# A change to a kernel

A Trainium2 kernel in raw Bass. Each change is traced through the code before it is run; then its result is given, and at the end why.

## The inputs

From the reference program:

~~~python
D_MODEL = 1024
BATCH = 1
SEQ = 512
DEPTH = 2
DEC_BATCH = 1
DEC_SEQ = 32
PAST_LEN = 1024
CHUNK = 64
Q_BLOCK = 128
MLA_HEADS = 8
MLA_D_NOPE = 64
MLA_D_ROPE = 32
MLA_D_V = 64
MLA_Q_RANK = 256
MLA_KV_RANK = 256
MLA_SCALE = (MLA_D_NOPE + MLA_D_ROPE) ** -0.5
ROPE_THETA = 10000.0
MASK_VALUE = -1e30
HG_HEADS = 4
HG_DK = 128
HG_DV = 128
LB_TINY = 1e-30
CM_CHUNK = 128
CM_GROUPS = 4
CM_WIDTH = 512
CM_GROUP_DIM = CM_WIDTH // CM_GROUPS
D_FF = -(-8 * D_MODEL // (3 * 256)) * 256
ALPHA = (2 * DEPTH) ** 0.25
BETA = (8 * DEPTH) ** -0.25
EPS = 1e-5
SPLIT_SIZES = (MLA_Q_RANK, MLA_KV_RANK, MLA_D_ROPE,
               HG_HEADS * HG_DK, HG_HEADS * HG_DK, HG_HEADS * HG_DV, HG_HEADS * HG_DV,
               CM_WIDTH, CM_WIDTH, D_MODEL, D_MODEL, D_MODEL)
D_IN = sum(SPLIT_SIZES)
kernel_name = "hybrid_mla_hgrn2_chunkmlp_stream_step"
~~~

The reference program's inputs, by name, type and shape:

~~~text
x_prompt: float32 [1, 512, 1024]
x_sample: float32 [1, 32, 1024]
cache_mla_ckv: float32 [2, 1, 1024, 256]
cache_mla_krope: float32 [2, 1, 1024, 32]
state_hgrn: float32 [2, 1, 4, 128, 128]
emb_ln_g: float32 [1024]
emb_ln_b: float32 [1024]
w_in: float32 [2, 1024, 6688]
q_norm_g: float32 [2, 256]
w_uq: float32 [2, 256, 768]
w_uk: float32 [2, 256, 8, 64]
kv_norm_g: float32 [2, 256]
w_uv: float32 [2, 256, 8, 64]
hg_lb: float32 [2, 512]
hg_norm_g: float32 [2, 4, 128]
cm_ln_g: float32 [2, 512]
cm_ln_b: float32 [2, 512]
cm_ws: float32 [2, 4, 128, 128]
cm_bs: float32 [2, 4, 128]
w_pa: float32 [2, 512, 1024]
w_pb: float32 [2, 512, 1024]
w_pc: float32 [2, 512, 1024]
w_o: float32 [2, 1024, 1024]
ln1_g: float32 [2, 1024]
ln1_b: float32 [2, 1024]
w_up: float32 [2, 1024, 5632]
w_down: float32 [2, 2816, 1024]
ln2_g: float32 [2, 1024]
ln2_b: float32 [2, 1024]
~~~

## The kernel

This version passes the check below. Parts that the changes do not touch are left out, as marked.

~~~python
from contextlib import ExitStack
import itertools
import numpy as np
import concourse.bass as bass
from concourse import mybir
F32 = mybir.dt.float32
F32R = mybir.dt.float32r
BF16 = mybir.dt.bfloat16
U8 = mybir.dt.uint8
ALU = mybir.AluOpType
ACT = mybir.ActivationFunctionType
AX = mybir.AxisListType
P = 128
DEPTH, D = 2, 1024
NP, NS = 512, 32
T = NP + NS
HALF = T // 2
PAST = 1024
KD = D // P
QR, KVR, ROPE, NOPE, HEADS, DV = 256, 256, 32, 64, 8, 64
QD = NOPE + ROPE
# ... lines 22 to 28 left out
POOL_LO = (1, 3, 5)
LEVELS = [1, 2, 4, 8, 16, 32, 64]
C_CKV, C_KR, C_HQ = QR, QR + KVR, QR + KVR + ROPE
C_HF, C_HI, C_HG, C_CU, C_CV, C_GATE = (C_HQ + 512 * i for i in range(1, 7))
# ... lines 33 to 38 stand in the diff
    units = [(0, None, 0)]
    for r in range(4):
        units += [(None, 2 * r, 0), (None, 2 * r, 1), (None, 2 * r + 1, 0)]
        units += [(r + 1, None, 0)] if r < 3 else []
        units += [(None, 2 * r + 1, 1)]
    return units
# ... lines 45 to 54 stand in the diff
        pair, c, part = unit_mb(n)
        if pair is not None:
            slots += [("query", n, 0, 4), ("query", n, 1, 4), ("keys", n, 0, 2)]
        else:
# ... lines 59 to 62 left out
    def at_slot(r, i):
        return next(j for j, slot in enumerate(slots) if slot[:3] == ("part", U_MB + 1 + 5 * r, 0)) + i
# ... lines 65 to 70 left out
    for r in range(4):
        rows_at = {}
        for i in range(8):
# ... lines 74 to 77 left out
            other("ACT", ends[first] + DUE["exp"], "exp", e)
            other("DVE", ends[first] + DUE["norm"], "norm", e)
            rows_at[i] = later(first, ROWS_LATER)
            tensor(rows_at[i], "rows", e)
            other("DVE", ends[rows_at[i]] + DUE["rows_out"], "rows_out", e)
        for c in range(4):
            slot = later(rows_at[2 * c + 1], VALUES_LATER)
            tensor(slot, "values", 4 * r + c)
            other("ACT", ends[slot] + DUE["heads_out"], "heads_out", 4 * r + c)
        slot = at_slot(r, 2)
        tensor(slot, "latent_q", r)
        other("ACT", ends[slot] + DUE["ql_out"], "ql_out", r)
        slot = at_slot(r, -5) if r else 2
        tensor(slot, "w_uk", r)
        other("ACT", ends[slot] + DUE["ukT_out"], "ukT_out", r)
# ... lines 93 to 99 stand in the diff
        if kind == "query":
            other("ACT", end + DUE["q_out"], "q_out", pair, k)
            other("DVE", end + DUE["rope"], "rope", pair, k)
            other("DVE", end + DUE["turn"], "turn", pair, k)
        elif kind == "keys":
            other("ACT", end + DUE["k_out"], "k_out", n, pair)
            if pair == 0:
                other("ACT", end + DUE["yb"], "yb_hi")
                other("DVE", end + DUE["yb"], "yb_lo")
        elif k == (3 if part else 7):
            if part:
                other("DVE", end + DUE["merge"], "merge", n, c)
            else:
                other("ACT", end + DUE["tanh"], "tanh", n, c)
# ... lines 114 to 158 left out
    for j, (kind, n, k) in enumerate(slots):
# ... lines 160 to 198 left out
def program(nc, A, OUT, ctx):
    def sb(name, shape, dt=F32):
        return ctx.enter_context(nc.sbuf_tensor(name, shape, dt))
# ... lines 202 to 226 left out
    def at_off(name, off, shape, dt=F32):
# ... lines 228 to 240 left out
    ckvh, ckvl = at_off("ckvh", 26112, [P, 2, T], F32R), at_off("ckvl", 30464, [P, 2, T], F32R)
# ... lines 242 to 248 left out
    S = at_off("S", 101376, [P, 2, HH, P])
# ... lines 250 to 256 left out
    krT = at_off("krT", 114176, [P, T])
# ... lines 258 to 260 left out
    qp, kp = at_off("qp", 51712, [P, 2, T]), at_off("kp", 60416, [P, 2, T])
# ... lines 262 to 266 left out
    qlat, qrs = at_off("qlat", 116352, [P, 2, HEADS * NS]), at_off("qrs", 118400, [P, HEADS * NS])
# ... lines 268 to 276 left out
    ring = ctx.enter_context(nc.psum_tensor("ring", [P, 2048], F32))
    bank = [ring[:, 512 * i:512 * i + 512] for i in range(4)]
    PER = {
        "w_hi": UNITS, "w_lo": UNITS, "w_used": UNITS,
# ... lines 281 to 284 left out
    for n in range(UNITS + 2):
        two = U_MB <= n < U_MA and unit_mb(n)[0] is not None
        count[n % RAW] += 32 if two else 16
        LOAD_AT.append(count[n % RAW])
# ... lines 289 to 296 stand in the diff
        "res_a": 8, "res_b": 8, "res_s": 16,
        "xu_col_hi": 1, "xu_col_lo": 1, "xu_hi": KD, "xu_lo": KD, "ln_r": 1, "ln_m": 1,
        "x_prod": KD, "x_norm": KD, "x_res": KD,
        "vec_load": 16 * 7, "cm_load": 16 * 4, "lb_done": 2,
# ... lines 301 to 304 left out
        "s_load": 16, "s_out": 32, "h_sq": 5, "h_rstd": 5, "h_stat": 3, "h_og": 5, "h_y": 2, "yb_hi": 4, "yb_lo": 4,
        "lat_sq": 2, "lat_stat": 4, "lat_rstd": 2, "lat_done": 2, "kr_done": 1,
        "lat_hi": 2, "lat_lo": 2, "ktm_out": 16 * 4,
        "q_tile": 8, "q_nope": 8, "q_rope": 8, "q_turned": 8, "uv_copy": 2, "uk_copy": 4, "ql_rope": 8,
        "a_max": 32, "a_bias": 32, "a_inv": 32, "a_prob": 32,
        "c_load": 32, "c_new": 3, "s_fill": 3, "s_fill2": 1, "s_max": 2, "s_bias": 2, "s_exp": 2, "s_inv": 2, "s_prob": 2,
# ... lines 311 to 326 left out
    def inc(name, times=1):
        if first_layer[0]:
            used[name] = used.get(name, 0) + times
        return S_(name), (16 if name in DMA_SEMS else 1)
    def at(name, layer, k):
        assert k + BEFORE.get(name, 0) > 0 or isinstance(layer, int) and layer > 0, name
        return S_(name), layer * PER[name] + (k + BEFORE.get(name, 0))
    def x_split(layer, k):
        which, k = k // KD, k % KD
        mine = [j for j in range(KD) if (j in POOL_LO) == (k in POOL_LO)]
        return at("x_lo_pool" if k in POOL_LO else "x_lo_dve", layer, len(mine) * which + mine.index(k) + 1)
# ... lines 338 to 344 stand in the diff
    BEFORE.update({"x_hi": KD, "x_lo_pool": len(POOL_LO), "x_lo_dve": KD - len(POOL_LO)})
    PRIMED = {"vector": ("tile_free0", "tile_free1", "w_lo", "cv_var", "cv_norm", "h_lo"), "tensor": ("w_used",)}
    for names in PRIMED.values():
# ... lines 348 to 351 left out
    def tile_view(t):
        return acc[t % 2][:, :].rearrange("p (b c) -> p b c", b=2)[:, :, 0:HALF]
    def flat_view(t):
        return acc[t % 2][:, 0:T].rearrange("p (b c) -> p b c", b=2)
    def wide_group(name):
        b = group_at[name] % 4
        return ring[:, 512 * b:512 * b + T].rearrange("p (b c) -> p b c", b=2)
    def mean_view(which):
        if which:
            return tile_view(tile_at["mean1"])
        b = group_at["mean00"] % 4
        return ring[:, 512 * b:512 * b + 1024].rearrange("p (b c) -> p b c", b=2)[:, :, 0:HALF]
    def up_view(t):
        return acc[t % 2][:, 2:1022].rearrange("p (b c) -> p b c", b=2)[:, :, 0:HALF]
# ... lines 366 to 369 left out
    def two(ap):
        return ap.rearrange("p (b c) -> p b c", b=2)
    def tile_freed(name, layer, i=0, per=0):
        t = tile_at[name]
        return at(f"tile_free{t % 2}", layer, t // 2 + 1 + (per // 2) * i)
    def tile_free(name, times=1):
        return inc(f"tile_free{tile_at[name] % 2}", times)
    def group_ready(name, layer):
        return at("group_ready", layer, group_at[name] + 1)
    def group_freed(name, layer):
        g = group_at[name]
        return at(f"group_free{g % 4}", layer, g // 4 + 1)
    def group_free(name):
        return inc(f"group_free{group_at[name] % 4}")
# ... lines 384 to 411 left out
    def passed(eng, name):
        eng.sem_inc(S_(f"{name}_passed"), 1)
# ... lines 414 to 429 left out
        def load(l, n, dst, src, i=0, per=0, first=True):
# ... lines 431 to 500 left out
    def _(pe):
        ngroup = [0]
        ntile = [0]
        def group(name, layer, pro=False):
            g = ngroup[0]
            ngroup[0] += 1
            group_at[name] = g
            if not (pro and g < 4):
                if pro:
                    pe.wait_ge(S_(f"group_free{g % 4}"), g // 4)
                else:
                    pe.wait_ge(*at(f"group_free{g % 4}", layer, g // 4))
            return bank[g % 4]
        def tile(name, layer, i=0, per=0):
            t = ntile[0]
            ntile[0] += 1
            tile_at[name] = t
            pe.wait_ge(*at(f"tile_free{t % 2}", layer, t // 2 + (per // 2) * i))
            return acc[t % 2]
        def unit_ready(layer, n, i=0, per=0):
# ... lines 521 to 528 left out
        def wide(dst, n, ks, hi, lo, k0=0, start=True, stop=True, kw=P, off=0, col=0, ready=None):
            w1, w2 = whi[n % 2], wlo[n % 2]
            last = None
            for a in range(ks):
                if ready:
                    pe.wait_ge(*ready(a))
                c = off + a * kw + col
                for q, (w, x) in enumerate(((w1, hi), (w1, lo), (w2, hi))):
                    for b in range(2):
                        last = pe.matmul(dst[:, b * 512:b * 512 + HALF], w[:, c:c + P],
                                         x[:, k0 + a, b * HALF:(b + 1) * HALF],
                                         start=start and a == 0 and q == 0, stop=stop and a == ks - 1 and q == 2)
            return last
        def token_major(layer, first, name):
            dsts = None
            for n in range(4):
# ... lines 545 to 559 left out
                last.then_inc(*inc("w_used"))
        def proj(layer, n, name):
            unit_ready(layer, n)
            dst = tile(name, layer)
            wide(dst, n, KD, xh, xl).then_inc(*inc("w_used"))
# ... lines 565 to 589 left out
        def mix(layer, c):
            g = group(f"mix{c}", layer)
            pe.wait_ge(*at("cv_done", layer, c + 1))
            if c == 0:
                for k in range(4):
                    pe.wait_ge(*group_freed(f"ws{k}", layer))
# ... lines 596 to 603 left out
        def tree_level(layer, v):
            if v == 0:
                pe.wait_ge(*tile_freed("hq3", layer))
# ... lines 607 to 639 left out
        def chunk_out(layer, c):
            g = group(f"o{c}", layer)
            w, q0 = (P, c * P) if c < 4 else (NS, NP)
            if c == 0:
                for k in range(4):
                    pe.wait_ge(*group_freed(f"tree7_{k}", layer))
            if c == 4:
                pe.wait_ge(*at("s_load", layer, 16))
            elif c > 0:
                pe.wait_ge(*group_freed(f"st{c - 1}", layer))
# ... lines 650 to 657 left out
        def chunk_state(layer, c):
            g = group(f"st{c}", layer)
            pe.wait_ge(*group_freed(f"kt{c}", layer))
# ... lines 661 to 698 left out
        def latents_to_rows(layer):
# ... lines 700 to 706 left out
            pe.wait_ge(*at("kr_done", layer, 1))
            g = group("krtm", layer)
            passed(pe, "pe")
            for c in range(5):
                t0 = c * P if c < 4 else T - P
                last = pe.transpose(g[:, c * P:(c + 1) * P - (P - ROPE)] if c < 4 else g[:, ROPE:2 * ROPE],
                                    krT[64:96, t0:t0 + P], ident[64:96, 64:96])
            last.then_inc(*inc("group_ready"))
        def head_queries(layer, n, r, j):
            if j == 0:
                unit_ready(layer, n)
                if r == 0:
                    pe.wait_ge(*at("lat_lo", layer, 2))
# ... lines 720 to 727 stand in the diff
            for k in range(2):
                last = pe.transpose(g[:, k * P:(k + 1) * P], ukf[:, k, :], ident)
            last.then_inc(*inc("group_ready"))
        def latent_q(layer, r):
            g = group(f"ql{r}", layer)
            pe.wait_ge(*group_freed(f"ukT{r}", layer))
            pe.wait_ge(*at("q_nope", layer, 2 * r + 2))
            for k in range(2):
                for j in range(2):
                    c = (2 * k + j) * NS
                    last = pe.matmul(g[:, c:c + NS], ukT[0:NOPE, j, k * P:(k + 1) * P], qp[0:NOPE, j, NP:T], start=True, stop=True)
            last.then_inc(*inc("group_ready"))
        def scores(layer, e):
            h, c = head_chunk(e)
# ... lines 742 to 751 stand in the diff
            g = group(f"t{e}", layer)
            pe.wait_ge(*at("a_prob", layer, e + 1))
            nk = (head_chunk(e)[1] + 1) * P
# ... lines 755 to 757 left out
        def attend(layer, p):
            r, c = divmod(p, 4)
            g = group(f"a{p}", layer)
            for j in range(2):
                pe.wait_ge(*group_freed(f"t{2 * p + j}", layer))
# ... lines 763 to 782 left out
        def sample_scores(layer, e):
            if e == 0:
                pe.wait_ge(*group_freed("ql3", layer))
                pe.wait_ge(*at("ql_rope", layer, 8))
                pe.wait_ge(*group_freed("crT1", layer))
                pe.wait_ge(*at("c_new", layer, 3))
            for c in range(3):
# ... lines 790 to 794 left out
                pe.matmul(g[:, 0:n], qrs[:, e * P:(e + 1) * P], krTs[:, ks], start=False, stop=True).then_inc(*inc("group_ready"))
# ... lines 796 to 803 left out
        def sample_values(layer, e):
            g = group(f"sol{e}", layer)
            for c in range(3):
                pe.wait_ge(*group_freed(f"st{e}_{c}T", layer))
# ... lines 808 to 812 left out
        def sample_heads(layer, e):
            g = group(f"sa{e}", layer)
            pe.wait_ge(*group_freed(f"sol{e}", layer))
# ... lines 816 to 821 left out
        def early_mean(layer, which, name):
            pe.wait_ge(*tile_freed(name, layer))
            for b in range(2):
                g = group(f"early{which}{b}", layer)
                pe.matmul(g[:, 0:HALF], ones_v, y[:, 0, b * HALF:(b + 1) * HALF], start=True, stop=True).then_inc(*inc("group_ready"))
# ... lines 827 to 844 left out
        def first_norm_mean(layer, b):
            g = group(f"mean0{b}", layer)
            pe.matmul(g[:, 0:HALF], ones_d, ysum[:, b * HALF:(b + 1) * HALF], start=True, stop=True).then_inc(*inc("group_ready"))
# ... lines 848 to 936 left out
        for name in PRIMED["tensor"]:
            pe.sem_inc(S_(name), 1)
        for l in layers():
# ... lines 940 to 957 left out
            for c in range(8):
# ... lines 959 to 965 left out
                wide(dst, n, 4, ych, ycl).then_inc(*inc("w_used"))
# ... lines 967 to 973 left out
            def with_steps(n, count, k0, dst, start, stop, steps):
                for k in range(count):
                    last = wide(dst, n, 1, xh, xl, k0=k0 + k, off=k * P, start=start and k == 0, stop=stop and k == count - 1)
                    if k == count - 1:
                        last.then_inc(*inc("w_used"))
# ... lines 979 to 1003 left out
            for n in range(2):
# ... lines 1005 to 1014 left out
                last.then_inc(*inc("w_used"))
            pe.wait_ge(*used_unit(l, U_UV + 1))
            pe.sem_inc(*inc("group_ready"))
# ... lines 1018 to 1021 left out
            for step, *arg in merge_b_order("PE"):
# ... lines 1023 to 1027 left out
                elif step == "part":
# ... lines 1029 to 1037 left out
                    if k == count - 1:
                        last.then_inc(*inc("w_used"))
# ... lines 1040 to 1049 left out
            for step, *arg in merge_a_order("PE"):
                if step == "part":
# ... lines 1052 to 1060 left out
                    if k == count - 1:
                        last.then_inc(*inc("w_used"))
# ... lines 1063 to 1117 left out
            with pe.Fori(1, KF // 2) as i:
                for j in range(4):
# ... lines 1120 to 1123 left out
                    last.then_inc(*inc("w_used", KF // 2 - 1))
            ntile[0] = t0 + 2 * KF
            for c in range(8):
                for j, (k0, kn) in enumerate(DOWN):
# ... lines 1128 to 1131 left out
                    if c == 0:
                        pe.wait_ge(*at("h_lo", l, k0 + kn))
                    wide(dst, n, kn, hh, hl, k0=k0, start=j == 0, stop=j == 2).then_inc(*inc("w_used"))
# ... lines 1135 to 1145 left out
    def _(act):
        def copy(dst, src):
            return act.activation(dst, src, ACT.Copy)
        def loaded(l, n, i=0, per=0):
            act.wait_ge(S_(f"load{n % RAW}"), l * PER[f"load{n % RAW}"] + (LOAD_AT[n] + 4 * per * i))
        def slot_free(l, n, i=0, per=0):
            act.wait_ge(*at("w_used", l, max(n - 1, 0) + per * i))
# ... lines 1153 to 1177 left out
        def next_hi(l, n):
            if n in (U_KR, U_KR + 1):
                hi_rope_key(l, n)
            elif U_MC <= n < U_CKV:
                hi_part(l, n, width=SLOT if (n - U_MC) % 2 == 0 else 4 * P)
            elif n in (U_UV, U_UV + 1):
                loaded(l, n)
                copy(uvr[:, n - U_UV, :], raw[n % RAW][:, 0:512]).then_inc(*inc("uv_copy"))
                hi_part(l, n, width=512)
            elif U_MB <= n < U_MA:
                pair, c, part = unit_mb(n)
                if pair is not None:
                    hi_pair(l, n, pair)
                else:
                    hi_part(l, n, width=SLOT if part == 0 else 4 * P)
            elif U_MA <= n < U_WO:
                hi_part(l, n, width=4 * P if unit_ma(n)[1] else SLOT)
            elif U_DN <= n < UNITS:
                hi_part(l, n, width=DOWN[(n - U_DN) % 3][1] * P)
            else:
                hi_part(l, n)
        def gate(l, name, n, k):
            act.wait_ge(*used_unit(l, n))
            if k >= 2:
                act.wait_ge(*tile_freed(f"p{name}{k - 2}", l))
            act.activation(two(gs[:, k % 2, :]), tile_view(tile_at[f"g{name}{k}"]), ACT.Sigmoid).then_inc(*tile_free(f"g{name}{k}"))
        def early_mean(l, which):
            for b in range(2):
                act.wait_ge(*group_ready(f"early{which}{b}", l))
                copy((gs[:, 0, :] if which else tmp[:, :])[:, b * HALF:(b + 1) * HALF], gbank(f"early{which}{b}")[:, 0:HALF]).then_inc(*group_free(f"early{which}{b}"))
# ... lines 1208 to 1221 left out
        def last_square(l, name):
            act.activation(small[:, 80:81], eps, ACT.Sqrt)
            act.wait_ge(*tile_freed(name, l))
# ... lines 1225 to 1228 left out
        def first_norm(l):
# ... lines 1230 to 1234 left out
            copy(two(rs[:, :]), wide_group("rstd0")).then_inc(*inc("ln_r"))
            act.wait_ge(*at("ln_r", l, 1))
            act.sem_inc(*group_free("rstd0"))
            act.sem_inc(*group_free("rest0"))
# ... lines 1239 to 1242 left out
        def rows_out(i):
# ... lines 1244 to 1257 left out
        def second_norm(l):
# ... lines 1259 to 1262 left out
            copy(two(tmp[:, :]), mean_view(1)).then_inc(*tile_free("mean1"))
# ... lines 1264 to 1301 left out
        for l in layers():
            for n in range(1, 4):
                next_hi(l, n + 1)
            for c in range(5):
# ... lines 1306 to 1308 left out
                else:
                    act.wait_ge(*used_unit(l, 3))
                    act.activation(vcm[:, c, :], acc[tile_at["cv4"] % 2][:, 0:512], ACT.Gelu).then_inc(*tile_free("cv4"))
            for k in range(4):
                next_hi(l, U_CU + k + 1)
                act.wait_ge(*used_unit(l, U_CU + k))
                act.activation(two(u[:, k, :]), tile_view(tile_at[f"cu{k}"]), ACT.Gelu).then_inc(*tile_free(f"cu{k}"))
# ... lines 1316 to 1320 left out
            for c in range(5):
# ... lines 1322 to 1324 left out
                else:
                    act.wait_ge(*used_unit(l, U_HI + 3))
                    copy(vhi[:, c, :], acc[tile_at["hi4"] % 2][:, 0:512]).then_inc(*tile_free("hi4"))
            for k in range(4):
# ... lines 1329 to 1331 left out
                act.activation(two(F[:, k, :]), tv, ACT.Sigmoid).then_inc(*inc("f_sig"))
                act.activation(two(K[:, k, :]), tv, ACT.Sigmoid, scale=-1.0).then_inc(*tile_free(f"hf{k}"))
            for k in range(4):
                next_hi(l, U_HQ + k + 1)
                act.wait_ge(*used_unit(l, U_HQ + k))
                copy(two(Q[:, k, :]), tile_view(tile_at[f"hq{k}"])).then_inc(*tile_free(f"hq{k}"))
            for k in range(4):
                next_hi(l, U_HG + k + 1)
                act.wait_ge(*used_unit(l, U_HG + k))
                act.activation(two(og[:, k, :]), tile_view(tile_at[f"hg{k}"]), ACT.Sigmoid).then_inc(*inc("og_sig"))
# ... lines 1342 to 1359 left out
            def latent_out(n, t, name, k):
                act.wait_ge(*used_unit(l, n))
                copy(two(t[:, k, :]), tile_view(tile_at[f"{name}{k}"])).then_inc(*tile_free(f"{name}{k}"))
            def latent_squares(which, t, name):
                for k in range(2):
                    act.wait_ge(*tile_freed(f"{name}{k}", l))
# ... lines 1366 to 1368 left out
            def latent_std(which):
                act.wait_ge(*at("lat_stat", l, 2 * which + 1))
                act.activation(small[:, L_STD + 5 * which:L_STD + 5 * which + 5], acc[tile_at[f"latn{which}"] % 2][:, 0:5],
                               ACT.Sqrt, bias=eps).then_inc(*tile_free(f"latn{which}"))
            def hgrn_squares(c):
                w, q0 = (P, c * P) if c < 4 else (NS, NP)
                act.wait_ge(*group_freed(f"o{c}", l))
# ... lines 1376 to 1408 left out
            copy(ckvh[:, :, :], ckvn[:, :, :]).then_inc(*inc("lat_hi"))
# ... lines 1410 to 1415 left out
            next_hi(l, U_UV + 1)
# ... lines 1417 to 1419 left out
            next_hi(l, U_MB)
# ... lines 1421 to 1424 left out
            act.wait_ge(*at("h_og", l, 5))
            act.wait_ge(*at("s_out", l, 32))
            for c in range(5):
# ... lines 1428 to 1433 stand in the diff
            copy(krtm[:, 4, :], gb_[:, 0, ROPE:2 * ROPE]).then_inc(*group_free("krtm"))
            def exps(e):
                nk = (head_chunk(e)[1] + 1) * P
# ... lines 1437 to 1441 left out
            def heads_out(p):
# ... lines 1443 to 1445 left out
            for step, *arg in merge_b_order("ACT"):
                if step == "hi":
                    next_hi(l, arg[0])
                elif step == "q_out":
# ... lines 1450 to 1452 left out
                        act.wait_ge(*group_ready(f"ql{pair - 1}", l))
                        act.wait_ge(*group_ready(f"s{8 * pair - 1}", l))
                    copy(two(qp[0:NOPE, j, :]), tile_view(tile_at[f"q{2 * pair + j}"])[0:NOPE]).then_inc(*inc("q_nope"))
# ... lines 1456 to 1464 stand in the diff
                        copy(ybh[:, h, :], o[:, h, :]).then_inc(*inc("yb_hi"))
                elif step == "tanh":
                    n, c = arg
                    act.wait_ge(*used_unit(l, n))
                    if c >= 2:
                        act.wait_ge(*tile_freed(f"pb{c - 2}", l))
                    act.activation(two(gs[:, c % 2, :]), tile_view(tile_at[f"gb{c}"]), ACT.Tanh, scale=0.5).then_inc(*tile_free(f"gb{c}"))
                elif step == "ukT_out":
                    pair, = arg
                    act.wait_ge(*group_ready(f"ukT{pair}", l))
                    for j in range(2):
                        ins = copy(ukT[0:NOPE, j, :], gbank(f"ukT{pair}")[64 * j:64 * j + 64, 0:KVR])
                    ins.then_inc(*group_free(f"ukT{pair}"))
                elif step == "ql_out":
# ... lines 1479 to 1495 left out
            def rope_keys():
                for h in range(2):
                    act.wait_ge(*group_ready(f"crT{h}", l))
                    act.wait_ge(*at("s_fill", l, 3))
# ... lines 1500 to 1525 left out
            for step, *arg in merge_a_order("ACT"):
                if step == "hi":
                    next_hi(l, arg[0])
                elif step == "tanh":
                    n, c = arg
                    act.wait_ge(*used_unit(l, n))
                    if c == 0:
                        act.wait_ge(*tile_freed("pb7", l))
                    act.activation(two(ga[:, c, :]), tile_view(tile_at[f"ga{c}"]), ACT.Tanh, scale=0.5).then_inc(*tile_free(f"ga{c}"))
                elif step == "keys_out":
                    cached_keys(*arg)
                elif step == "new_keys":
                    for k in range(2):
                        copy(ckvT[:, k, PAST:PAST + NS], ckvn[:, k, NP:T]).then_inc(*inc("c_new"))
                    act.wait_ge(*at("s_fill", l, 3))
                    copy(krTs[64:96, PAST:PAST + NS], krT[64:96, NP:T]).then_inc(*inc("c_new"))
# ... lines 1542 to 1553 left out
                elif step == "ya_hi":
                    if arg[0] == 0:
                        act.wait_ge(*group_freed("a15", l))
                        copy(yah[:, :, 0:NP], att[:, :, 0:NP]).then_inc(*inc("ya_hi"))
                    else:
                        act.wait_ge(*group_freed("sa1", l))
# ... lines 1560 to 1619 left out
    def _(dve):
# ... lines 1621 to 1629 left out
        def next_lo(l, n):
            if n in (U_KR, U_KR + 1):
                dve.wait_ge(*at("w_hi", l, n + 1))
                r = raw3(n, 4, ROPE)
                w, h = (t[n % 2][:, 0:512].rearrange("p (k c) -> p k c", c=P) for t in (wlo, whi))
                tt(w[:, :, 64:96], r, f32(h[:, :, 64:96]), ALU.subtract)
                negated_lo(w[:, :, 96:112], r[:, :, 16:32], f32(h[:, :, 96:112]))
                tt(w[:, :, 112:128], r[:, :, 0:16], f32(h[:, :, 112:128]), ALU.subtract).then_inc(*inc("w_lo"))
            elif U_MC <= n < U_CKV:
                lo_part(l, n, width=SLOT if (n - U_MC) % 2 == 0 else 4 * P)
            elif n in (U_UV, U_UV + 1):
                lo_part(l, n, width=512)
            elif U_MB <= n < U_MA:
                pair, c, part = unit_mb(n)
                if pair is None:
                    lo_part(l, n, width=SLOT if part == 0 else 4 * P)
                else:
                    dve.wait_ge(*at("w_hi", l, n + 1))
                    r = raw[n % RAW][:, 0:4 * QD].rearrange("p (k c) -> p k c", c=QD)
                    w, h = (t[n % 2][:, 0:4 * P].rearrange("p (k c) -> p k c", c=P) for t in (wlo, whi))
                    tt(w[:, :, 0:QD], r, f32(h[:, :, 0:QD]), ALU.subtract)
                    negated_lo(w[:, :, QD:QD + 16], r[:, :, NOPE + 16:QD], f32(h[:, :, QD:QD + 16]))
                    tt(w[:, :, QD + 16:P], r[:, :, NOPE:NOPE + 16], f32(h[:, :, QD + 16:P]), ALU.subtract)
                    tt(wlo[n % 2][:, 4 * P:6 * P], raw[n % RAW][:, 4 * QD:4 * QD + 2 * P], f32(whi[n % 2][:, 4 * P:6 * P]),
                       ALU.subtract).then_inc(*inc("w_lo"))
            elif U_MA <= n < U_WO:
                lo_part(l, n, width=4 * P if unit_ma(n)[1] else SLOT)
            elif U_DN <= n < UNITS:
                lo_part(l, n, width=DOWN[(n - U_DN) % 3][1] * P)
            else:
                lo_part(l, n)
# ... lines 1661 to 1676 left out
        def residual(l, which, k, name, used):
# ... lines 1678 to 1680 left out
            if k == 7:
                dve.wait_ge(*at("res_s", l, 8 * which + 7))
                tt(two(ysum[:, :]), two(ysum[:, :]), tile_view(tile_at[name]), ALU.add).then_inc(*inc("res_s"))
            tt(two(y[:, k, :]), two(y[:, k, :]), tile_view(tile_at[name]), ALU.add).then_inc(*tile_free(name))
            if 0 < k < 7:
                dve.wait_ge(*tile_freed(name, l))
# ... lines 1687 to 1693 left out
        def early_center(l, which, k):
            if k == 0:
                for b in range(2):
                    dve.wait_ge(*group_freed(f"early{which}{b}", l))
# ... lines 1698 to 1703 left out
        def norm_sums(l, which):
            dve.wait_ge(*group_ready(f"sums{which}", l))
            dve.tensor_copy(small[:, 81:86], gbank(f"sums{which}")[:, 0:5]).then_inc(*group_free(f"sums{which}"))
            dve.wait_ge(*group_freed(f"sums{which}", l))
            tt(small[:, 81:86], small[:, 81:86], small[:, 81:86], ALU.mult).then_inc(*inc("ln_square"))
        def norm_var(l, which):
# ... lines 1710 to 1712 left out
            dve.wait_ge(*group_freed(f"squares{which}", l))
            dve.sem_inc(*inc("ln_var"))
# ... lines 1715 to 1717 left out
        def first_norm(l):
# ... lines 1719 to 1725 left out
            dve.scalar_tensor_tensor(two(tmp[:, :]), mean_view(0), -1.0, two(rs[:, :]), ALU.mult, ALU.mult).then_inc(*inc("ln_m"))
            dve.wait_ge(*at("ln_m", l, 1))
            for name in ("mean00", "mean01"):
                dve.sem_inc(*group_free(name))
        def rows_out(i):
# ... lines 1731 to 1734 left out
        def last_norm(l):
            mean, mean_sq, stats = small[:, 81:86], small[:, 20:25], gbank("yStats")
            dve.wait_ge(*tile_freed("dn7", l))
# ... lines 1738 to 1760 left out
        def second_norm(l):
            def center(k):
                if k == 1:
                    dve.wait_ge(*tile_freed("mean1", l))
                tt(two(y[:, k, :]), two(y[:, k, :]), two(tmp[:, :]) if k else mean_view(1), ALU.subtract).then_inc(*inc("ln_exact"))
# ... lines 1766 to 1772 left out
            for k in range(KD):
# ... lines 1774 to 1778 left out
                if k == 7:
                    dve.wait_ge(*at("ln_scaled", l, KD))
                    dve.sem_inc(*tile_free("rstd1"))
# ... lines 1782 to 1791 left out
        for name in PRIMED["vector"]:
            dve.sem_inc(S_(name), 1)
# ... lines 1794 to 1812 left out
        for c in range(5):
# ... lines 1814 to 1816 left out
            if c == 1:
                dve.wait_ge(S_("pro_group"), 2)
                dve.tensor_copy(pcol[:, 0:16], bank[0][:, 0:16]).then_inc(S_("group_free0"), 1)
                dve.tensor_copy(lbcol[:, 0, :, :], bank[1][:, 16:24].rearrange("p (l h) -> p l h", l=DEPTH)).then_inc(S_("group_free1"), 1)
                dve.wait_ge(S_("group_free1"), 1)
# ... lines 1822 to 1826 left out
        dve.wait_ge(S_("group_free0"), 1)
# ... lines 1828 to 1850 left out
        for l in layers():
# ... lines 1852 to 1856 left out
            def cv_stats(c):
                if c < 4:
                    dve.wait_ge(*group_freed(f"cv{c}", l))
                else:
                    dve.wait_ge(*tile_freed("cv4", l))
# ... lines 1862 to 1874 left out
            def mixed(c):
# ... lines 1876 to 1883 left out
                dve.wait_ge(*group_freed(f"mix{c}", l))
# ... lines 1885 to 1893 left out
            def after_cu(k):
# ... lines 1895 to 1898 left out
                if k == 1:
# ... lines 1900 to 1903 left out
                    for g_ in range(4):
                        dve.wait_ge(*group_freed(f"ws{g_}", l))
# ... lines 1906 to 1917 left out
            def after_hf(k):
                dve.wait_ge(*at("f_sig", l, k + 1))
                dve.tensor_scalar(F[:, k, :], F[:, k, :], lbl[:, 0, k:k + 1], lbl[:, 1, k:k + 1], ALU.mult, ALU.add).then_inc(*inc("f_done"))
                dve.wait_ge(*tile_freed(f"hf{k}", l))
# ... lines 1922 to 1924 left out
            dve.wait_ge(*tile_freed("cu3", l))
            projections(U_HQ, 4, mixed)
            def after_hg(k):
# ... lines 1928 to 1930 left out
                dve.scalar_tensor_tensor(two(og[:, k, :]), two(og[:, k, :]), vcol[:, V_HGG + k:V_HGG + k + 1],
                                         tile_view(tile_at[f"hg{k}"]), ALU.mult, ALU.mult).then_inc(*tile_free(f"hg{k}"))
# ... lines 1933 to 1936 left out
            def level_select(v, c):
# ... lines 1938 to 1946 left out
                elif v > 5:
                    mm = LEVELS[v - 1]
                    g3 = gbank(name)[:, 0:HH * 64].rearrange("p (h n) -> p h n", h=HH)
                    dve.wait_ge(*group_freed(f"tree{v - 1}_{c}", l))
# ... lines 1951 to 1955 left out
                else:
# ... lines 1957 to 1961 left out
                    dve.wait_ge(*group_freed(f"tree{v - 1}_{c}", l))
# ... lines 1963 to 1984 left out
            for c in range(8):
# ... lines 1986 to 1990 left out
                dve.wait_ge(*tile_freed(f"gc{c}", l))
                dve.wait_ge(*used_unit(l, U_MC + 2 * c + 1))
                tt(two(m[:, c, :]), two(gs[:, c % 2, :]), tile_view(tile_at[f"pc{c}"]), ALU.mult).then_inc(*tile_free(f"pc{c}"))
            def state_after(c):
# ... lines 1995 to 1999 left out
                if c < 4:
                    dve.wait_ge(*group_freed(f"st{c - 1}", l))
# ... lines 2002 to 2008 left out
            def latent_recip(which):
                dve.wait_ge(*tile_freed(f"latn{which}", l))
                dve.reciprocal(small[:, L_RSTD + 5 * which:L_RSTD + 5 * which + 5],
                               small[:, L_STD + 5 * which:L_STD + 5 * which + 5]).then_inc(*inc("lat_rstd"))
            def latent(which, t, gcol):
# ... lines 2014 to 2017 left out
                ins.then_inc(*tile_free(f"latr{which}"))
                dve.wait_ge(*tile_freed(f"latr{which}", l))
                dve.sem_inc(*inc("lat_done"))
            def latent_lo(which, lo, t, hi):
                dve.wait_ge(*at("lat_hi", l, which + 1))
                tt(lo[:, :, :], t[:, :, :], f32(hi[:, :, :]), ALU.subtract).then_inc(*inc("lat_lo"))
            def rope_key():
                dve.wait_ge(*used_unit(l, U_KR + 1))
                kv_ = tile_view(tile_at["kr"])
                tt(two(krT[64:96, :]), kv_[64:96], two(rot[64:96, :]), ALU.mult)
                tt(two(tmp[64:96, :]), kv_[96:128], two(rot[96:128, :]), ALU.mult).then_inc(*tile_free("kr"))
                dve.wait_ge(*tile_freed("kr", l))
                tt(krT[64:96, :], krT[64:96, :], tmp[64:96, :], ALU.add).then_inc(*inc("kr_done"))
            def tokens_of(t, c):
                return t[:, :, c * P:(c + 1) * P] if c < 4 else t[:, :, NP:T]
            def hgrn_gate(c):
                dve.wait_ge(*at("h_sq", l, c + 1))
                tt(tokens_of(o, c), tokens_of(o, c), tokens_of(og, c), ALU.mult).then_inc(*inc("h_og"))
            def hgrn_recip(c):
                dve.wait_ge(*group_freed(f"hn{c}", l))
                dve.reciprocal(small[:, H_RSTD + HH * c:H_RSTD + HH * c + HH],
                               small[:, H_STD + HH * c:H_STD + HH * c + HH]).then_inc(*inc("h_rstd"))
            def hgrn_scale(i):
                dve.wait_ge(*at("h_stat", l, i + 1))
                for c in HR_CHUNKS[i]:
                    dve.wait_ge(*at("h_og", l, c + 1))
# ... lines 2044 to 2046 left out
                    ins.then_inc(*(tile_free(f"hr{i}") if c == HR_CHUNKS[i][-1] else inc("h_y")))
# ... lines 2048 to 2060 left out
            next_lo(l, U_KR + 1)
            state_after(3)
            hgrn_scale(0)
            latent_lo(0, ckvl, ckvn, ckvh)
            hgrn_gate(2)
            hgrn_recip(2)
            hgrn_gate(3)
            next_lo(l, U_UV)
            latent_recip(1)
            rope_key()
            state_after(4)
            next_lo(l, U_UV + 1)
            hgrn_recip(3)
            latent(1, cqn, V_QG)
# ... lines 2075 to 2082 stand in the diff
                dve.wait_ge(*group_ready(f"s{e}", l))
                if e >= 2:
                    dve.wait_ge(*at("a_bias", l, e - 1))
                dve.tensor_reduce(small[:, 50 + e % 2:51 + e % 2], gbank(f"s{e}")[:, 0:nk], AX.X, ALU.max).then_inc(*inc("a_max"))
                dve.wait_ge(*at("a_max", l, e + 1))
                if e >= 4:
                    dve.wait_ge(*group_freed(f"s{e - 4}", l))
                dve.tensor_scalar(small[:, 36 + e % 4:37 + e % 4], small[:, 50 + e % 2:51 + e % 2], -SCALE, None, ALU.mult).then_inc(*inc("a_bias"))
            def normalise(e):
                nk = (head_chunk(e)[1] + 1) * P
                dve.wait_ge(*group_freed(f"s{e}", l))
# ... lines 2094 to 2104 left out
            for step, *arg in merge_b_order("DVE"):
                if step == "lo":
                    next_lo(l, arg[0])
                elif step == "rope":
                    pair, j = arg
                    h = 2 * pair + j
                    qv = tile_view(tile_at[f"q{h}"])
# ... lines 2112 to 2115 left out
                    tt(two(qp[64:96, j, :]), qv[64:96], two(rot[64:96, :]), ALU.mult).then_inc(*inc("q_rope"))
                    if h > 0:
                        dve.wait_ge(*at("q_turned", l, h))
                    dve.wait_ge(*at("q_nope", l, h + 1))
                    tt(two(tmp[64:96, :]), qv[96:128], two(rot[96:128, :]), ALU.mult).then_inc(*tile_free(f"q{h}"))
                elif step == "turn":
                    pair, j = arg
# ... lines 2123 to 2133 stand in the diff
                    for h in range(HH):
                        dve.wait_ge(*at("yb_hi", l, h + 1))
                        tt(ybl[:, h, :], o[:, h, :], f32(ybh[:, h, :]), ALU.subtract).then_inc(*inc("yb_lo"))
                elif step == "merge":
                    n, c = arg
                    dve.wait_ge(*tile_freed(f"gb{c}", l))
                    dve.wait_ge(*used_unit(l, n))
                    dve.scalar_tensor_tensor(two(gs[:, c % 2, :]), two(gs[:, c % 2, :]), 1.0, tile_view(tile_at[f"pb{c}"]),
                                             ALU.add, ALU.mult).then_inc(*inc("mrg_t"))
                    dve.wait_ge(*at("mrg_t", l, c + 1))
                    dve.scalar_tensor_tensor(m[:, c, :], gs[:, c % 2, :], 0.5, m[:, c, :], ALU.mult, ALU.add).then_inc(*tile_free(f"pb{c}"))
                elif step == "max":
                    maxima(*arg)
                elif step == "norm":
# ... lines 2148 to 2151 left out
            dve.memset(krTs[:, :], 0.0).then_inc(*inc("s_fill"))
            dve.wait_ge(*at("ktm_out", l, 64))
            dve.memset(ps[:, PAST:PAST + 96], MASKED).then_inc(*inc("s_fill"))
            def sample_max(e):
                for c in range(3):
                    dve.wait_ge(*group_freed(f"ss{e}{c}", l))
                dve.wait_ge(*(at("s_fill", l, 3) if e == 0 else at("s_fill2", l, 1)))
# ... lines 2159 to 2169 left out
            for step, *arg in merge_a_order("DVE"):
# ... lines 2171 to 2183 left out
                elif step == "merge":
                    n, k = arg
                    dve.wait_ge(*tile_freed(f"ga{k}", l))
                    dve.wait_ge(*used_unit(l, n))
                    dve.scalar_tensor_tensor(two(ga[:, k, :]), two(ga[:, k, :]), 1.0, tile_view(tile_at[f"pa{k}"]),
                                             ALU.add, ALU.mult).then_inc(*tile_free(f"pa{k}"))
                    dve.wait_ge(*tile_freed(f"pa{k}", l))
# ... lines 2191 to 2209 left out
            def up_normalised(j, f, i, times):
                t, col = tile_at[f"up{j}"], UP_COL + 2 * (j % 2)
                dst = gs[:, j % 2, :]
                dve.wait_ge(*at("w_used", l, U_UP + j + 1 + 4 * i))
# ... lines 2214 to 2216 left out
                tt(two(dst), up_view(t), two(rs[:, :]), ALU.mult).then_inc(*tile_free(f"up{j}", times))
                dve.wait_ge(*tile_freed(f"up{j}", l, i, 4))
# ... lines 2219 to 2265 left out
    def _(pool):
# ... lines 2267 to 2284 left out
        for l in layers():
# ... lines 2286 to 2297 left out
            pool.wait_ge(*group_freed("st3", l))
# ... lines 2299 to 2303 left out
            pool.wait_ge(*group_freed("st4", l))
            passed(pool, "pool")
            pool.dma_start(OUT["st_s"][l, 0].rearrange("h k v -> k h v"), S[:, 0, :, :]).then_inc(S_("s_out"), 16)
            pool.wait_ge(*at("h_og", l, 5))
            pool.wait_ge(*group_ready("hn4", l))
            passed(pool, "pool")
            for j in range(2):
                pool.dma_start(qp[96:100, j, :], A["mask_rows"][0]).then_inc(S_("mask_rows"), 16)
                pool.dma_start(kp[96:100, j, :], A["mask_rows"][1]).then_inc(S_("mask_rows"), 16)
# ... lines 2313 to 2317 left out
            pool.wait_ge(*group_freed("krtm", l))
# ... lines 2319 to 2365 left out
~~~

## The check

Each version is built for the chip and then run in the instruction-level simulator with its race detector on. The run must end, and the outputs must be finite and agree with the reference within bounds. A version can fail by a data race, a semaphore race, a deadlock, NaN or inf, wrong values, a read of memory that it has not written, or a refusal by the build. The simulator fills memory that was never written with NaN and refuses most reads of bytes that still belong to an earlier tile.

## Change 1, to the kernel above

~~~diff
--- before.py
+++ after.py
@@ -33,6 +33,7 @@
 RAW = 4
 SLOT = 8 * P
 U_CV, U_CU, U_HI, U_HF, U_HQ, U_HG, U_MC, U_CKV, U_CQ, U_KR = 0, 4, 8, 12, 16, 20, 24, 40, 42, 44
+RING_KEYS = (0, 1)
 U_UV, U_MB, U_MA, U_WO, U_UP, U_DN, UNITS = 46, 48, 68, 84, 92, 136, 160
 DOWN = [(0, 8), (8, 8), (16, 6)]
 def merge_b_units():
@@ -45,10 +46,10 @@
 MB_UNITS = merge_b_units()
 def unit_mb(u):
     return MB_UNITS[u - U_MB]
-SCORES_AT = [(0, 1, 3, 5, 8, 11, 14, 17)] * 3 + [(0, 1, 3, 5, 7, 9, 11, 13)]
+SCORES_AT = [(0, 2, 3, 5, 8, 11, 14, 17)] + [(0, 1, 3, 5, 8, 11, 14, 17)] * 2 + [(0, 1, 3, 5, 7, 9, 11, 13)]
 ROWS_LATER, VALUES_LATER = 8, 3
-DUE = {"max": 1.2, "exp": 2.3, "norm": 3.6, "rows_out": 0.6, "heads_out": 1.4, "tanh": 0.3, "merge": 0.5, "q_out": 0.2, "k_out": 0.2,
-       "rope": 0.2, "turn": 2.2, "ukT_out": 0.6, "ql_out": 0.8, "lo": 1.5, "lo_pair": 2.0, "yb": 1.5}
+DUE = {"max": 1.2, "exp": 2.3, "norm": 3.6, "rows_out": 0.6, "heads_out": 1.4, "tanh": 0.3, "merge": 0.5, "q_out": 0.2, "k_out": -0.1,
+       "rope": 0.2, "turn": 2.2, "ukT_out": 0.6, "ql_out": 0.8, "lo": 1.5, "lo_pair": 2.0, "yb": 3}
 def merge_b_order(engine):
     slots = []
     for n in range(U_MB, U_MA):
@@ -93,7 +94,7 @@
     for j, (kind, n, k, parts) in enumerate(slots):
         start, end = ends[j] - parts, ends[j]
         pair, c, part = unit_mb(n)
-        if k == 0 and kind != "keys":
+        if k == 0 and kind != "keys" and n > U_MB:
             paired = n + 1 < U_MA and unit_mb(n + 1)[0] is not None
             other("ACT", start, "hi", n + 1)
             other("DVE", start + DUE["lo_pair" if paired else "lo"], "lo", n + 1)
@@ -289,8 +290,8 @@
     for s in range(RAW):
         PER[f"load{s}"] = count[s] - (16 if s < 2 else 0)
     PER.update({
-        "tile_free0": 0, "tile_free1": 0, "group_ready": 212,
-        "group_free0": 53, "group_free1": 53, "group_free2": 53, "group_free3": 53,
+        "tile_free0": 0, "tile_free1": 0, "group_ready": 216,
+        "group_free0": 54, "group_free1": 54, "group_free2": 54, "group_free3": 54,
         "x_hi": KD, "x_lo_pool": len(POOL_LO), "x_lo_dve": KD - len(POOL_LO), "ln_biased": KD,
         "ln_ahead": 2, "ln_stat": 2, "ln_centered": 14, "ln_exact": 8, "ln_square": 2, "ln_var": 2, "ln_std": 2, "ln_sq": 16, "sq_sum": 12,
         "ln_rstd": 2, "ln_scaled": 8,
@@ -338,7 +339,7 @@
     DMA_SEMS = {"mask_rows", "load0", "load1", "load2", "load3", "vec_load", "cm_load", "s_load", "s_out", "ktm_out",
                 "c_load", "v_out", "xin_load", "y_out", "const_load", "xv_load"}
     tile_at, group_at = {}, {}
-    TILES = 152
+    TILES = 150
     PER["tile_free0"], PER["tile_free1"] = (TILES + 1) // 2, TILES // 2
     GROUPS = PER["group_ready"]
     PRO_GROUPS = 12
@@ -720,8 +721,18 @@
             dst = tile(f"q{2 * r + j}", layer)
             wide(dst, n, 2, cqh, cql, kw=2 * P, col=j * P).then_inc(*inc("q_tile"))
         def head_keys(layer, n, r):
-            dst = tile(f"k{r}", layer)
-            wide(dst, n, 2, ckvh, ckvl, off=4 * P).then_inc(*inc("w_used"))
+            if r in RING_KEYS:
+                group(f"k{r}", layer)
+                group(f"k{r}_half", layer)
+                b = group_at[f"k{r}"] % 4
+                assert b < 3
+                dst = ring[:, 512 * b:512 * b + 1024]
+            else:
+                dst = tile(f"k{r}", layer)
+            last = wide(dst, n, 1, ckvh, ckvl, off=4 * P, stop=False)
+            if r in RING_KEYS:
+                last.then_inc(inc("group_ready", 2)[0], 2)
+            wide(dst, n, 1, ckvh, ckvl, k0=1, off=5 * P, start=False).then_inc(*inc("w_used"))
         def w_uk_turned(layer, r):
             g = group(f"ukT{r}", layer)
             pe.wait_ge(*at("uk_copy", layer, r + 1))
@@ -742,10 +753,11 @@
             j, nk = h % 2, (c + 1) * P
             g = group(f"s{e}", layer)
             if e % 8 == 0:
-                pe.wait_ge(*tile_freed(f"k{h // 2}", layer))
-                pe.wait_ge(*at("ql_rope", layer, h + 2))
+                pe.wait_ge(*(group_freed(f"k{h // 2}_half", layer) if h // 2 in RING_KEYS else tile_freed(f"k{h // 2}", layer)))
                 if e == 0:
                     pe.wait_ge(*at("mask_rows", layer, 64))
+            if e % 8 < 2:
+                pe.wait_ge(*at("ql_rope", layer, h + 1))
             pe.matmul(g[:, 0:nk], qp[0:QD + 4, j, c * P:(c + 1) * P], kp[0:QD + 4, j, 0:nk], start=True,
                       stop=True).then_inc(*inc("group_ready"))
         def probs_to_rows(layer, e):
@@ -1428,6 +1440,8 @@
                 act.wait_ge(*group_ready(f"ktm{c}", l))
                 dst = ktm[:, c, :] if c < 4 else ctm[:, 8, :]
                 copy(dst, gbank(f"ktm{c}")[:, 0:KVR]).then_inc(*group_free(f"ktm{c}"))
+                if c == 1:
+                    next_hi(l, U_MB + 1)
             act.wait_ge(*group_ready("krtm", l))
             gb_ = gbank("krtm")[:, :].rearrange("p (c s) -> p c s", c=4)
             copy(krtm[:, 0:4, :], gb_[:, :, 0:ROPE])
@@ -1456,9 +1470,15 @@
                 elif step == "k_out":
                     n, pair = arg
                     act.wait_ge(*used_unit(l, n))
-                    kv_ = tile_view(tile_at[f"k{pair}"])
+                    kv_ = wide_group(f"k{pair}") if pair in RING_KEYS else tile_view(tile_at[f"k{pair}"])
                     copy(two(kp[0:NOPE, 0, :]), kv_[0:NOPE])
-                    copy(two(kp[0:NOPE, 1, :]), kv_[NOPE:P]).then_inc(*tile_free(f"k{pair}"))
+                    last = copy(two(kp[0:NOPE, 1, :]), kv_[NOPE:P])
+                    if pair in RING_KEYS:
+                        last.then_inc(*group_free(f"k{pair}"))
+                        act.wait_ge(*group_freed(f"k{pair}", l))
+                        act.sem_inc(*group_free(f"k{pair}_half"))
+                    else:
+                        last.then_inc(*tile_free(f"k{pair}"))
                 elif step == "yb_hi":
                     act.wait_ge(*tile_freed("hr2", l))
                     for h in range(HH):
@@ -2075,8 +2095,13 @@
             latent_lo(1, cql, cqn, cqh)
             next_lo(l, U_MB)
             hgrn_gate(4)
+            dve.wait_ge(*at("kr_done", l, 1))
+            for j in range(2):
+                dve.tensor_copy(kp[64:96, j, :], krT[64:96, :])
+            dve.memset(qrs[:, :], 0.0).then_inc(*inc("s_fill"))
+            hgrn_recip(4)
             hgrn_scale(1)
-            hgrn_recip(4)
+            next_lo(l, U_MB + 1)
             hgrn_scale(2)
             def maxima(e):
                 nk = (head_chunk(e)[1] + 1) * P
@@ -2123,11 +2148,8 @@
                     h = 2 * pair + j
                     dve.wait_ge(*tile_freed(f"q{h}", l))
                     tt(qp[64:96, j, :], qp[64:96, j, :], tmp[64:96, :], ALU.add).then_inc(*inc("q_turned"))
-                    if pair == 0:
-                        dve.tensor_copy(kp[64:96, j, :], krT[64:96, :])
-                        if j == 0:
-                            dve.memset(qrs[:, :], 0.0).then_inc(*inc("s_fill"))
-                            dve.wait_ge(*at("s_fill", l, 1))
+                    if h == 0:
+                        dve.wait_ge(*at("s_fill", l, 1))
                     dve.wait_ge(*at("q_turned", l, h + 1))
                     dve.tensor_copy(qrs[64:96, h * NS:(h + 1) * NS], qp[64:96, j, NP:T]).then_inc(*inc("ql_rope"))
                 elif step == "yb_lo":
~~~

### Trace

1. Hunks in order.
 - `RING_KEYS = (0, 1)` is added.
 - `SCORES_AT` row 0 becomes (0, 2, 3, ...). `DUE["k_out"]` becomes -0.1 and `DUE["yb"]` becomes 3.
 - The merge-b schedule no longer prepares unit U_MB+1 at n = U_MB.
 - `group_ready` goes 212 to 216, each `group_free` 53 to 54, `TILES` 152 to 150.
 - `head_keys` for r in {0, 1} writes two adjacent ring banks instead of an acc tile.
 - `scores` changes its waits on keys and `ql_rope`.
 - ACT calls `next_hi(l, U_MB + 1)` inside the ktm loop, and `k_out` frees two ring groups.
 - DVE copies `kp[64:96]` and clears `qrs` early, moves `hgrn_recip(4)`, and calls `next_lo(l, U_MB + 1)` early. The `turn` step loses those copies.

2. Counts. Two keys pairs use two groups each, so four more groups: 212 + 4 = 216, and 216/4 = 54. Two tiles k0 and k1 vanish: 152 - 2 = 150, with 75 per parity. After k1 the group index has shifted by 4 and the tile index by 2, so every later bank (`mean00` included) and every later acc parity, the Fori tiles included, is unchanged.

3. Matmul arithmetic. The old call had ks=2, off=4P, so a=0 read column 4P with x[0] and a=1 read column 5P with x[1]. The new first call has ks=1, off=4P; the second has k0=1, off=5P, which gives c=5P and x[:, 1]. `start` is true only for a=0, q=0 of the first call, on both banks; the second call has start=False and its last product stops. The partial sums sit in banks b and b+1 with no other group opened between, and `first_mm` clears only its own bank. By the Trainium skill's page "PSUM — Partial Sum Buffer" the later products then add. The values agree.

4. View. `dst = ring[:, 512*b : 512*b+1024]`, and `wide` writes columns 0:272 and 512:784. `wide_group` reads 544 columns from 512*b split in two with b=2: that would be columns 0:272 and 272:544, if the slice `512 * b:512 * b + T` is taken. Does `k_out` therefore read the wrong second half? The printed definition is `return ring[:, 512 * b:512 * b + T].rearrange("p (b c) -> p b c", b=2)`, with T = 544 and c = 272. Token half 1 was written at 512*b + 512 .. 512*b + 783. The view takes 512*b + 272 .. 512*b + 543, so only its last 32 columns (512..543) are token half 1's first 32 values, and columns 272..511 of bank b are not written by this group at all.

5. Is another view meant? `mean_view(0)` uses `512 * b:512 * b + 1024` followed by `[:, :, 0:HALF]`, which is the layout of `wide` in a ring pair. `tile_view` likewise slices `[:, :, 0:HALF]` from 512-wide halves. `wide_group("rstd0")` serves a contiguous result of T columns. The new line is `kv_ = wide_group(f"k{pair}") if pair in RING_KEYS else ...`, and no hunk changes `wide_group`. The copy shape is legal: [64, 2, 272] on both sides, so nothing refuses it.

6. What `kp` receives. For tokens 0..271, `kp[0:64]` is right. For tokens 272..511 it gets bank b's columns 272..511, left from an earlier group. For tokens 512..543 it gets the projection of tokens 272..303. Are the stale columns written at all? Earlier groups such as `cv` or a score group of nk = 512 fill whole banks; the prior contents are mostly finite, yet which group used bank b last is in omitted lines. The first 256 columns of the transposes ktm do not reach 272. A bank never written past 272 would give an unwritten read, but tree and token-major groups of 512 columns run in all four banks earlier in the layer.

7. Use of the wrong keys. `scores` multiplies by `kp[0:QD + 4, j, 0:nk]`, nk up to 512. Chunks c=2 (nk=384) and c=3 (nk=512) read tokens 272 onward, for heads 0 to 3. Attention over wrong keys is finite but off by far more than rounding, and it flows into the outputs.

8. Synchronisation of the ring pair. PE waits on the frees of banks b and b+1 in the two `group` calls. `then_inc(..., 2)` lifts `group_ready` by 2, matching two groups; PE completes in order, so later waits keep their meaning. `k_out` waits on `used_unit`, frees bank b, waits for that, then frees the half. `scores` waits on the half's free. Does that view reach into bank b+1? Columns 512..543 do, still owned by the half group, so no race.

9. `ql_rope`. At e%8 = 0 and 1, chunk 0 with j = 0 and 1, the wait is h+1. `turn` for h increments `ql_rope` after waiting on `q_turned` h+1, and `rope` had waited on `q_nope` h+1. The qp rows are ready.

10. Early `kp[64:96]` copy. The source `krT` is covered by `wait_ge(kr_done)`. PE reads it after `ql_rope`, preceded on DVE by the wait on `s_fill` 1, which sits on the memset behind the copies. The pool waits for `h_og` 5 and `hn4` before writing rows 96:100, which hints at an overlay; the DVE copy precedes `hgrn_recip(4)` and its `hn4` wait. The offsets of the squares buffer are left out, so no race follows.

11. Early unit 49. `next_hi` at c == 1 comes after ktm0 and ktm1 are freed, so ktm4 and krtm can take their banks. The PE position of unit 47's use is left out; no cycle shows.

12. Weighing. The view mismatch of steps 4 to 7 is certain on every schedule and sits in printed lines. The step 10 overlay is only possible. The stale columns are most likely finite, so the forecast is finite values that differ from the reference, with NaN from unwritten columns as the lesser alternative.

Verdict before the run: it gives wrong values (chance of passing: 5 in 100).

### Result

The version failed with a data race.

~~~text
RaceCondition: Single-core race (core 0)
WRITE(kp_94) without proper synchronization with prior op READ(og_69) which is DVE instruction #282, but this WRITE is only synchronized with DVE instructions through #276.
Prior Instruction I-16791 : DVE TensorTensor wait:S[h_sq]>=5 out=[dt.float32@o_73_set+512:[[2176, 128], [544, 4], [1, 32]]] in=[dt.float32@o_73_set+512:[[2176, 128], [544, 4], [1, 32]], dt.float32@og_69_set+512:[[2176, 128], [544, 4], [1, 32]]] op=AluOpType.mult  update:S[h_og]++1
Current Instruction I-16794 : DVE TensorCopy out=[dt.float32@kp_94_set+70176:[[1088, 32], [1, 544]]] in=[dt.float32@krT_89_set+34816:[[544, 32], [1, 544]]] 
~~~

## Trying a fix

The WRITE in the message is the `kp[64:96, 1, :]` copy, I-16794: offset 70176 is 64 * 1088 + 544. The READ is `hgrn_gate(4)`, I-16791, which reads `og` from column 512 and raises `h_og` on completion. `kp` shares bytes with `og`, but the added copies wait only on `kr_done`, so DVE is ordered through #276, not #282. The early copy set this off. Pool waits on `h_og` 5 and `hn4` before it writes this area; the repair gives DVE both orderings, the second by taking `hgrn_recip(4)` first, since squares likely lie there too. Separately, steps 4 to 7 hold: `wide` writes halves 512 columns apart and `wide_group` reads them 272 apart. `k_out` needs the two-bank view; changing `wide_group` would disturb `rstd0`.

~~~diff
--- before.py
+++ after.py
@@ -1471,5 +1471,9 @@
                     n, pair = arg
                     act.wait_ge(*used_unit(l, n))
-                    kv_ = wide_group(f"k{pair}") if pair in RING_KEYS else tile_view(tile_at[f"k{pair}"])
+                    if pair in RING_KEYS:
+                        kb = group_at[f"k{pair}"] % 4
+                        kv_ = two(ring[:, 512 * kb:512 * kb + 1024])[:, :, 0:HALF]
+                    else:
+                        kv_ = tile_view(tile_at[f"k{pair}"])
                     copy(two(kp[0:NOPE, 0, :]), kv_[0:NOPE])
                     last = copy(two(kp[0:NOPE, 1, :]), kv_[NOPE:P])
@@ -2096,9 +2100,10 @@
             next_lo(l, U_MB)
             hgrn_gate(4)
+            hgrn_recip(4)
+            dve.wait_ge(*at("h_og", l, 5))
             dve.wait_ge(*at("kr_done", l, 1))
             for j in range(2):
                 dve.tensor_copy(kp[64:96, j, :], krT[64:96, :])
             dve.memset(qrs[:, :], 0.0).then_inc(*inc("s_fill"))
-            hgrn_recip(4)
             hgrn_scale(1)
             next_lo(l, U_MB + 1)
~~~

The wait for `h_og` 5 orders all five gate reads before both copies, and `hgrn_recip(4)` brings the `hn4` ordering. The new view matches both halves that `wide` writes and stays inside the two groups held. No semaphore count changes. The remaining risks are another user of the `qrs` bytes, whose overlay is left out, and the early preparation of unit 49. These seem smaller than the two faults closed, so a pass is more likely than not. Chance of passing: 73 in 100.

The patched version passed the check.

The run confirms that the patched version passes in the simulator; it was not run on a chip. The wait for `h_og` 5 cures the race. The order through #276 does not come from the wait on `kr_done`, as was said before the run: `rope_key` raises that semaphore before `latent(1, ...)`, `latent_lo(1, ...)` and `next_lo(l, U_MB)`, which hold more instructions than lie between #276 and #282. What matters is that no wait before the copies covers #282. Moving `hgrn_recip(4)` first adds order that the message did not ask for. Its ground, squares in those bytes, is a guess at left-out lines, so whether it was needed is open. No run tested that move or the new view alone.

## Why change 1 failed

The deciding rule comes from the message: queue order on DVE is not synchronisation, even for a write after a read. Before the change the copies stood in `turn`, behind the wait of `rope` on `q_nope`. ACT raises `q_nope` only after its own wait for `h_og` 5, so the copies were ordered after the last gate. Harm on a chip is unclear: the Trainium skill's "VectorE: DVE Perf Modes" measures stale reads after writes, removed by one intervening op; that is not this hazard.

The trace in hindsight. Step 10 failed. It saw that Pool waits for `h_og` 5 before writing `kp` rows and called this a hint at an overlay, then looked at `hn4` and a squares buffer and closed with "no race follows". It did not ask whether DVE itself waits for its fifth `h_og`. The printed lines show such a wait at most in the `hgrn_scale` calls behind the copies. Together with Pool's wait, this made the race a strong suspicion. Step 12 ranked it as merely possible, and the verdict named the wrong kind of failure.

Steps 4 to 7 found a separate real fault, the view of `wide_group`. The patched version takes 1024 columns and slices `0:HALF`. That this fault alone gives finite wrong values was not run. Step 9's "chunk 0" rests on `head_chunk`, which is not printed.

To carry over. When a write into hand-placed SBUF is moved earlier, list the waits it used to stand behind, direct or through another engine, those that cover its own engine's last reads included. A semaphore that another engine awaits before writing the same buffer can show which one to look for.
